# A change to a kernel

A Trainium2 kernel in raw Bass. Each change is traced through the code before it is run; then its result is given, and at the end why.

## The inputs

From the reference program:

~~~python
D_MODEL = 2048
BATCH = 1
SEQ = 256
DEPTH = 1
HEAD_DIM = 64
Q_BLOCK = 128
RMS_EPS = 1e-6
MASK_VALUE = -1e30
ALIBI_MAX_EXP = 8.0
FOX_HEADS = 7
NSA_HEADS = 8
NSA_KV_GROUPS = 2
NSA_CMP_LEN = 32
NSA_CMP_STRIDE = 16
NSA_SEL_BLOCK = 64
NSA_TOP_N = 16
NSA_WINDOW = 512
NSA_FORCE_SCORE = 1e4
DIL_CONFIGS = ((128, 1), (512, 4), (2048, 16))
DIL_HEADS_PER_GROUP = 3
DIL_HEADS = DIL_HEADS_PER_GROUP * len(DIL_CONFIGS)
DIFF_HEADS = 4
DIFF_QK_DIM = 64
DIFF_V_DIM = 2 * DIFF_QK_DIM
MIX_WIDTH = (FOX_HEADS + NSA_HEADS + DIL_HEADS) * HEAD_DIM + DIFF_HEADS * DIFF_V_DIM
D_FF = ((8 * D_MODEL + 3 * 256 - 1) // (3 * 256)) * 256
NSA_KV = NSA_KV_GROUPS * HEAD_DIM
N_IN = sum(w for _, w in IN_SPLITS)
CHUNK = 64
N_MEM = 256
NORM_EPS = 1e-6
NEG_INF = -1e30
A_HEADS = 8
A_HEAD_DIM = 128
A_WIDTH = A_HEADS * A_HEAD_DIM
A_LEFT_CHUNKS = 8
A_BAND = (A_LEFT_CHUNKS + 1) * CHUNK
REL_CLIP = 128
B_HEADS = 16
B_HEAD_DIM = 64
B_WIDTH = B_HEADS * B_HEAD_DIM
DECAY_LORA = 64
def setup_inputs(seed=0):
    out = dict(first_inputs(seed))
    for name, value in second_inputs(seed + 1).items():
        if name != "x":
            out[name + "_2"] = value
    return out
def setup_inputs(seed=0):
    import zlib
    import numpy as np
    out = dict(_drawn_inputs(seed))
    spreads = {}
    factors = {'norm_mix_g': 8.0,
     'norm_ffn_g': 7.757,
     'fox_f_bias': 3.138,
     'nsa_cmp_pos': 6.67,
     'diff_lambda': 3.861,
     'diff_subln_g': 8.0,
     'a_q_g_2': 8.0,
     'a_k_g_2': 8.0,
     'b_mu_w_2': 64.0,
     'b_k_k_2': 64.0,
     'b_k_a_2': 11.862,
     'b_ln_b_2': 22.434,
     'mem_norm_g_2': 8.0,
     'c_q_g_2': 8.0,
     'c_k_g_2': 8.0,
     'a_rel_bias_2': 8.0,
     'b_w2_2': 5.679,
     'b_ln_w_2': 4.788}
    for name, (base, spread) in spreads.items():
        noise = np.random.default_rng([zlib.crc32(name.encode()), seed]).standard_normal(out[name].shape)
        drawn = base * np.exp(spread * noise) if base else spread * noise
        out[name] = jnp.asarray(drawn.astype(out[name].dtype))
    for name, factor in factors.items():
        out[name] = (out[name] * factor).astype(out[name].dtype)
    return out
~~~

## The kernel

This version passes the check below. Parts that the changes do not touch are left out, as marked.

~~~python
import concourse.bass as bass
from concourse import mybir
from contextlib import ExitStack
import numpy as np
P = 128
SEQ = 256
TT = SEQ // P
D = 2048
KT = D // P
DH = 64
FOX, NSA, DIL, DIFF = 7, 8, 9, 4
N_CMP = 15
CMP_LEN, CMP_STRIDE = 32, 16
D_FF = 5632
KF = D_FF // P
CH = 512
LOAD = KT * CH
# ... lines 18 to 25 left out
N_ADA, N_EARLY, N_MID = 24, 8, 12
PLAN = {}
def plan_loads():
    at = 0
# ... lines 30 to 32 left out
        PLAN[name] = (at, n)
        at += n
    return at
N_LOADS = plan_loads()
CONST = {}
def place(table, *items):
    at = 0
# ... lines 40 to 43 left out
N_CONST = place(CONST, ("ident", 128), ("ones", 128), ("tri", 128), ("valid", 2))
N_ALIBI, N_DIL = 8, 9
N_TAB = N_ALIBI + N_DIL + 1
TAB_W = 3 * P
VEC = {}
N_VEC = place(VEC, ("c", 16), ("ada_b", 96), ("norm_mix", 16), ("norm_ffn", 16), ("norm_2", 16), ("mem_norm", 16),
# ... lines 50 to 60 left out
UNIT_ORDER = [(qt, p) for qt, g in GROUP_SEQ for p in GROUPS[g]]
N_ATT = len(UNIT_ORDER)
UNIT = LOAD // 4
# ... lines 64 to 69 left out
W_IN_ORDER = (7, 8, 0, 1, 4, 5, 2, 9, 10, 11, 3, 6)
N_DENSE = 8
# ... lines 72 to 128 left out
        first, first_low = (at_mm[v, 0], at_mm[v, 8]) if v < end else (len(order) - 1, len(order) - 1)
        for half in range(2):
# ... lines 131 to 140 left out
HOSTED = 4 * N_DENSE
HOSTED_LOADS = W_IN_ORDER[N_DENSE:]
# ... lines 143 to 146 left out
def plan_hosted():
# ... lines 148 to 163 left out
    for v in range(HOSTED + 2, LAST_HOSTED + 2):
        n = at_mm[v - 2, PER_UNIT - 1]
        first, first_low = (at_mm[v, 0], at_mm[v, 8]) if v < LAST_HOSTED else (N_STEPS - 1, N_STEPS - 1)
        for half in range(2):
            high[min(n + half, first)].append((v, half))
            low[min(n + 1 + half, first_low)].append((v, half))
    evict = [[] for _ in range(N_STEPS)]
    for k, (i, q, of) in enumerate(HOSTED_UNITS):
        if q == of - 1:
            for m in range(TT):
# ... lines 174 to 183 stand in the diff
        n = 2 * t + j
        return N_ALIBI + N_DIL if n < FOX else N_ALIBI + n - FOX
    if kind == "diff":
        return 2 * t + 1
# ... lines 188 to 194 left out
def constants():
    c = np.zeros((P, N_CONST), np.float32)
    a, n = CONST["ident"]; c[:, a:a + n] = np.eye(P)
# ... lines 198 to 203 left out
    tabs = np.zeros((N_TAB, SEQ, SEQ), np.float32)
    for i in range(N_ALIBI):
        tabs[i] = np.where(dist >= 0, -np.float32(2.0 ** (-(i + 1))) * dist, NEG)
# ... lines 207 to 235 left out
    at, r = 0, {}
# ... lines 237 to 250 left out
def take(w, columns):
    padded = np.concatenate([w, np.zeros((w.shape[0], 1), w.dtype)], 1)
    return padded[:, columns]
class Steps:
    def __init__(self, engine, semaphore, start=0):
        self.engine, self.semaphore, self.n = engine, semaphore, start
# ... lines 257 to 262 left out
def hybrid_blocks(nc, A, out):
    ctx = ExitStack()
    with ctx:
# ... lines 266 to 271 left out
        Wb = sb("weights", 2, LOAD)
        xT = sb("xT", KT, SEQ)
        h = sb("h", TT, D)
        xn = sb("xn", TT, D)
        arena = sb("arena", 22000)
        cst = sb("cst", N_CONST)
        misc = sb("misc", 870)
        psum = ctx.enter_context(nc.psum_tensor("psum", [P, 8, CH], F32))
        ACC, TRB, OB = 0, 4, 6
# ... lines 281 to 283 left out
        ident, ones, tri = const("ident"), const("ones"), const("tri")
# ... lines 285 to 290 left out
        early = arena[:, 12288:12288 + LOAD].rearrange("p (b k) -> p b k", k=D)
        C_MOVED = 20
        qk = arena[:, 0:8192].rearrange("p (t s) -> p t s", s=SEQ)
        tm = arena[:, 8192:12288].rearrange("p (m n) -> p m n", m=TT)
        tabs = arena[:, 12288:12288 + N_TAB * TAB_W].rearrange("p (t w) -> p t w", w=TAB_W)
        at = 12288 + N_TAB * TAB_W
# ... lines 297 to 301 left out
        cmp_w1 = xn[:].rearrange("p m n -> p (m n)").rearrange("p (v l e) -> p v l e", v=2, l=CMP_LEN)
        o = xn
        vec = sb("vec", 16 + 96 + 64 + FOX + 256 + 128 + 64 + 128)
        def v_(name):
            a, n = VEC[name]
            return vec[:, a:a + n]
        g_row = arena[:, 14336:14336 + D]
        xT_flat = xT[:].rearrange("p k s -> p (k s)")
        g_row2 = xT_flat[:, 2048:4096]
        g_dram = nc.dram_tensor("g_kept", (2, D), F32, kind="Internal").ap()
        g_tmp2 = xn[:].rearrange("p m n -> p (m n)")[:, 0:1024].rearrange("p (m n) -> p m n", m=TT)
        g_tmp = arena[:, 16384:16384 + 1024].rearrange("p (m n) -> p m n", m=TT)
        def parts(name, byte, *shape):
            return nc.alloc_sbuf_tensor_at(name, [P, *shape], F32R, offset=byte)
        FFN_U, DOWN_U = unit_of(PLAN["ffn"][0]), unit_of(PLAN["down"][0])
        DOWN_K = KF // 4
        LO_A = 40
        h_hi = parts("h_high", at_byte["arena"], KF, SEQ)
        h_lo_a = parts("h_low_a", at_byte["arena"] + 4 * KF * SEQ, LO_A, SEQ)
        h_lo_b = parts("h_low_b", at_byte["xn"] + 4 * 3072, KF - LO_A, SEQ)
        def h_low(k):
# ... lines 323 to 344 stand in the diff
        stat, rstd = small(2), small(2)
        sums = small(2 * NPAIR * TT).rearrange("p (m i) -> p m i", m=TT)
        nmax = small(2 * NPAIR * TT).rearrange("p (m i) -> p m i", m=TT)
# ... lines 348 to 358 left out
        root_bias = fac[:, 0, 20:22]
        final_col = sums[:, 0, 0:KT]
        early_row, junk = Wb[:, 1, 2 * UNIT:3 * UNIT], Wb[:, 1, 3 * UNIT:3 * UNIT + 1024].rearrange("p (m n) -> p m n", m=TT)
# ... lines 362 to 390 left out
        s_ = S
# ... lines 392 to 402 left out
        def tokens(at, n=W3):
# ... lines 404 to 409 left out
        mem_x, mem_out = tokens(0, D), tokens(8192, D)
# ... lines 411 to 570 left out
        def act_block2(act, copy, final_squares, rounds, high, split_transposes, woven):
# ... lines 572 to 584 left out
            def unit_exps(n, qt, t, from_psum):
# ... lines 586 to 588 left out
                for j in range(2):
                    nk = SEQ if from_psum else P * (qt + 1)
                    src = psum[:, SB + n % 2, j * SEQ:(j + 1) * SEQ] if from_psum else prob2[:, n % 2, j, 0:nk]
                    A_(prob2[:, n % 2, j, 0:nk], src, ACT.Exp, bias=nmax[:, qt, 2 * t + j:2 * t + j + 1],
                       accum_out=sums[:, qt, 2 * t + j:2 * t + j + 1]).then_inc(s_["exps"], 1)
# ... lines 594 to 1098 left out
        def dve_block2(dve, step, scale_columns, split_transposes, z_rounds, low, low_half):
# ... lines 1100 to 1539 left out
            def w_o_residual(nb):
                c = slice(nb * CH, (nb + 1) * CH)
                s = nb % 2
                if nb == 3:
                    for m in range(TT):
                        if m == 0:
                            dve.wait_ge(s_["row_done"], 3)
                        else:
                            dve.wait_ge(s_["unit_done"], N_UNITS)
                        V.tensor_tensor(h[:, m, c], h[:, m, c], psum[:, 2 * s + m], ALU.add).then_inc(s_["x2_done"], 1)
                    return
                dve.wait_ge(s_["unit_done"], unit_of(PLAN["w_o"][0] + nb, 3) + 1)
                V.tensor_tensor(h[:, :, c], h[:, :, c], psum[:, 2 * s:2 * s + 2], ALU.add).then_inc(s_["x2_done"], 1)
                if nb < 2:
                    dve.wait_ge(s_["x2_done"], nb + 1)
                    V.tensor_copy(small0[:, 0:1], cst[:, 0:1]).then_inc(s_["acc_free"], 1)
# ... lines 1556 to 1570 left out
        def _(sp):
            sp.dma_start(vec[:], A["vec"][:, 0:vec.shape[1]]).then_inc(s_["vec_in"], 16)
            sp.dma_start(cst[:], A["const"]).then_inc(s_["const_in"], 16)
            sp.dma_start(mem_x[:, 1], A["mem"][P:SEQ]).then_inc(s_["mem_in1"], 16)
            for u in range(16):
                if u >= RING:
                    sp.wait_ge(s_["mem_done"], u - RING + 1)
                src = A["loads"][PLAN["mem"][0] + u // 4][:, u % 4 * UNIT:(u % 4 + 1) * UNIT]
                sp.dma_start(ring[:, u % RING], src).then_inc(s_[f"mem_unit{u % RING}"], 16)
            for g in range(N_UNITS):
                if g < RING:
                    sp.wait_ge(s_["mem_done"], 16 - RING + g + 1)
                else:
                    sp.wait_ge(s_["unit_done"], g - RING + 1)
                if g == LORA:
                    src = A["lora_w"].rearrange("p k n -> p (k n)")
                else:
                    load, q = source_of(g)
                    src = A["loads"][load][:, q * UNIT:(q + 1) * UNIT]
# ... lines 1590 to 1595 left out
            for m in range(TT):
                sp.wait_ge(s_["x2_done"], 4 + m)
                sp.dma_start(stored[:, m, 3 * CH:4 * CH], h[:, m, 3 * CH:4 * CH]).then_inc(s_["out_stored"], 16)
            sp.wait_ge(s_["out_stored"], 80)
# ... lines 1600 to 1608 stand in the diff
            for i, (n, b) in enumerate(EARLY):
                if i == 9:
                    pool.dma_start(h[:], A["x"].rearrange("(m p) n -> p m n", p=P)).then_inc(s_["x_in"], 16)
                if i >= 4:
                    pool.wait_ge(s_["early_used"], i - 3)
                pool.dma_start(early[:, i % 4], A["ada_early"][n, b // 2][:, b % 2 * D:(b % 2 + 1) * D])\
                    .then_inc(s_[f"ada_in{i % 4}"], 16)
            def g_save(n):
                pool.dma_start(g_dram[n].rearrange("(k p) -> p k", p=P), mod[:, (32, 80)[n]:(32, 80)[n] + KT],
                               allow_slow_non_contiguous=True).then_inc(s_["g_kept"], 16)
# ... lines 1619 to 1665 stand in the diff
            pool_block2(pool)
        @block.scalar
        def _(act):
            step = Steps(act, s_["act_step"])
            rounds = [0]
            def copy(out_, in_, scale=1.0):
                return nc.scalar.activation(out_, in_, ACT.Copy, scale=scale)
            def square_sums(src, n):
                for m in range(TT):
                    nc.scalar.activation(xn[:, m], src[:, m], ACT.Square, accum_out=stat[:, m:m + 1])\
                      .then_inc(s_["stat_ready"], 1)
                act.wait_ge(s_["root_ready"], 2 * n + 1)
                nc.scalar.activation(rstd[:], stat[:], ACT.Sqrt).then_inc(s_["root_ready"], 1)
            def read_transposes(n_tiles, scale=None, bias=None, dst=None, factor=1.0):
                dst = xT if dst is None else dst
                for r in range(n_tiles // 2):
                    bank = TRB + rounds[0] % 2
                    rounds[0] += 1
                    act.wait_ge(s_["tr_ready"], rounds[0])
# ... lines 1685 to 1695 left out
            def high(g):
                act.wait_ge(UNIT_IN[g % RING], 16 * (g // RING + 1))
                if g >= 2:
                    act.wait_ge(s_["unit_done"], g - 1)
                copy(unit_hi[:, g % 2], ring[:, g % RING]).then_inc(s_["unit_high"], 1)
            def split_transposes(n_tiles, dst, scale=None, bias=None, first=0):
                for r in range(first // 2, (first + n_tiles) // 2):
                    bank = TRB + rounds[0] % 2
                    rounds[0] += 1
                    act.wait_ge(s_["tr_ready"], rounds[0])
# ... lines 1706 to 1723 left out
            def square_part(src, out_, a, nb, parts=range(TT)):
                for m in parts:
                    nc.scalar.activation(out_[:, m], src[:, m], ACT.Square, accum_out=squares[:, m, a, nb:nb + 1])\
                      .then_inc(s_["stat_ready"], 1)
            def mixer_squares(nb):
                c = slice(nb * CH, (nb + 1) * CH)
                for m in range(TT):
                    act.wait_ge(s_["h_ready"], nb + 1 + (nb == 3 and m))
                    nc.scalar.activation(xn[:, m, c], h[:, m, c], ACT.Square, accum_out=squares[:, m, 0, nb:nb + 1])\
                      .then_inc(s_["stat_ready"], 1)
            def final_squares(nb):
                if nb:
                    act.wait_ge(s_["stat_ready"], 12 + 4 * nb)
# ... lines 1737 to 1748 left out
            for i in range(2):
                copy(small0[:, i:i + 1], cst[:, 0:1]).then_inc(s_["acc_free"], 1)
            act.wait_ge(s_["vec_in"], 16)
# ... lines 1752 to 1760 stand in the diff
                copy(mem_out[:, :, i * CH:(i + 1) * CH], psum[:, 2 * (i % 2):2 * (i % 2) + 2])\
                    .then_inc(s_["acc_free"], 1)
            read_mem(0)
            act.wait_ge(s_["x_in"], 16)
# ... lines 1765 to 1775 stand in the diff
            split_quarter(0)
            split_quarter(1)
            high(0)
# ... lines 1779 to 1786 left out
            def projected(pos):
                i = W_IN_ORDER[pos]
                act.wait_ge(s_["unit_done"], pos + 7 if pos < 2 else 4 * pos + 4)
                src = psum[:, 2 * (pos % 2):2 * (pos % 2) + 2]
                if i < 8:
                    copy(qk[:, 4 * i:4 * i + 4], src.rearrange("p b (c s) -> p (b c) s", s=SEQ),
# ... lines 1793 to 1796 left out
                copy(tm[:, :, (i - 8) * CH:(i - 7) * CH], src).then_inc(s_["acc_free"], 1)
            for pos in range(2, N_DENSE):
                for q in range(4):
# ... lines 1800 to 1808 left out
                    if (pos, q) == (3, 0):
                        act.wait_ge(s_["cmp_hidden"], 1)
# ... lines 1811 to 1821 left out
                    if (pos, q) == (5, 0):
                        act.wait_ge(s_["crow_sum"], 1)
                        copy(crow, psum[0:FOX, TRB, 0:SEQ], scale=-1.0).then_inc(s_["crow_ready"], 1)
# ... lines 1825 to 1827 left out
                        copy(kcT[:], psum[:, OB, 0:N_CMP]).then_inc(s_["kc_ready"], 1)
# ... lines 1829 to 1833 left out
            def exps(n):
                qt, p = UNIT_ORDER[n]
                nk = keys(n)
                act.wait_ge(s_["scored"], n + 1)
                for j in range(2):
                    nc.scalar.activation(prob[:, n % 2, j, 0:nk], prob[:, n % 2, j, 0:nk], ACT.Exp,
                                         bias=nmax[:, qt, 2 * p + j:2 * p + j + 1],
                                         accum_out=sums[:, qt, 2 * p + j:2 * p + j + 1]).then_inc(s_["exps"], 1)
            def read_probT(n):
                nk = keys(n)
                act.wait_ge(s_["pt_sum"], n + 1)
# ... lines 1845 to 1848 left out
                copy(probT(n)[0:rows_, :, 0:w],
                     psum[0:rows_, TRB].rearrange("p (j k) -> p j k", j=2)[:, :, 0:w]).then_inc(s_["pt_ready"], 1)
            def diff_root(qt):
                act.wait_ge(s_["diff_in"], 2 * qt + 1)
                nc.scalar.activation(diff_ss[:, qt], diff_ss[:, qt], ACT.Sqrt).then_inc(s_["diff_in"], 1)
            def hosted_high(g, half):
                if half == 0:
                    act.wait_ge(UNIT_IN[g % RING], 16 * (g // RING + 1))
                    act.wait_ge(s_["unit_done"], g - 1)
                c = slice(half * UNIT // 2, (half + 1) * UNIT // 2)
                copy(unit_hi[:, g % 2, c], ring[:, g % RING, c]).then_inc(s_["unit_high" if half else "hosted_half"], 1)
            def hosted_read(i, m, g):
                if m == 0:
                    act.wait_ge(s_["hosted_done"], i + 1)
                else:
                    act.wait_ge(s_["unit_done"], g + 1)
# ... lines 1865 to 1871 stand in the diff
                    copy(tm[:, m, (load - 8) * CH:(load - 8) * CH + w], src[:, 0:w]).then_inc(s_["hosted_free"], 1)
                else:
                    copy(qk[:, 4 * load + 2 * m:4 * load + 2 * m + 2], src.rearrange("p (c s) -> p c s", s=SEQ),
                         scale=DH ** -0.5 if load < 4 else 1.0).then_inc(s_["hosted_free"], 1)
            def bank_round(r, bank):
                rounds[0] += 1
                act.wait_ge(s_["tr_ready"], rounds[0])
                copy(z_hi[:, 2 * r:2 * r + 2], psum[:, bank].rearrange("p (k s) -> p k s", k=2)).then_inc(s_["z_split"], 1)
            for n in range(N_STEPS):
                if 2 <= n < N_ATT + 2:
# ... lines 1882 to 1884 left out
                if n < N_ATT:
# ... lines 1886 to 1894 left out
                if n in FD_ROUNDS:
                    act.wait_ge(s_["unit_done"], unit_of(PLAN["w_in"][0] + HOSTED_LOADS[-1], FD_ROUNDS.index(n) // 2) + 1)
# ... lines 1897 to 1909 left out
            act.wait_ge(s_["root_ready"], 5)
            nc.scalar.activation(rstd[:], stat[:], ACT.Sqrt).then_inc(s_["root_ready"], 1)
# ... lines 1912 to 1914 left out
            for v in range(END1 - FFN_U):
                i, u = divmod(v, 8)
                if i < 11 and u == 6:
                    act.wait_ge(s_["unit_done"], FFN_U + 8 * i + 4)
# ... lines 1919 to 1930 left out
        def _(pe):
# ... lines 1932 to 1945 left out
            def unit(g, k0, bank, first, last, x_hi_, x_lo_, width=CH, before_low=None, by_rows=False):
# ... lines 1947 to 1962 left out
                ins.then_inc(s_["unit_done"], 1)
            def unit_features(g, k0, bank, first, last):
# ... lines 1965 to 1975 left out
                ins.then_inc(s_["unit_done"], 1)
            def woven(src, ready, first):
                before = rounds[0]
                def transposed(q):
                    ready(q)
                    transposes(src, KT // 4, q * KT // 4)
# ... lines 1982 to 1986 left out
                for q in range(4):
                    pe.wait_ge(s_["z_split"], before - KT // 2 + 2 * q + 2)
# ... lines 1989 to 1991 left out
            def split_product(name, first=0, count=None):
                base, n = PLAN[name]
                for i in range(first, first + (n - first if count is None else count)):
                    pe.wait_ge(s_["acc_free"], FIRST_ACC[name] + i + 1)
                    for q in range(4):
# ... lines 1997 to 2004 stand in the diff
                if q == 0:
                    pe.wait_ge(s_["acc_free"], FIRST_ACC["mem"] + i + 1)
                pe.wait_ge(s_[f"mem_unit{u % RING}"], 16 * (u // RING + 1))
# ... lines 2008 to 2012 left out
            for u in range(16):
# ... lines 2014 to 2016 left out
                if u < 2:
                    transposes(xn, KT // 4, 8 + 4 * u)
                if u == 11:
                    pe.wait_ge(s_["norm_ready"], 4)
                if u in (11, 13, 15):
                    transposes(xn, KT // 4, 2 * (u - 11))
            def cmp_hidden():
                pe.wait_ge(s_["w1_in"], 32)
# ... lines 2025 to 2031 left out
                ins.then_inc(s_["cmp_hidden"], 1)
            base, acc = PLAN["w_in"][0], FIRST_ACC["w_in"]
            for q in range(4):
                if q == 0:
                    pe.wait_ge(s_["acc_free"], acc + 1)
                pe.wait_ge(s_["tr_free"], KT // 2 + 2 * q + 2)
# ... lines 2038 to 2043 left out
            for pos in range(2, N_DENSE):
                pe.wait_ge(s_["acc_free"], acc + pos + 1)
                for q in range(4):
# ... lines 2047 to 2052 left out
                    if (pos, q) == (4, 1):
                        pe.wait_ge(s_["logf_ready"], 1)
                        row = psum[0:FOX, TRB]
# ... lines 2056 to 2058 left out
                        col = psum[:, TRB, SEQ:SEQ + TT * FOX].rearrange("p (m i) -> p m i", m=TT)
# ... lines 2060 to 2071 left out
            def scores(n):
# ... lines 2073 to 2086 left out
                for j in range(2):
                    r = slice(j * DH, j * DH + DH)
                    key = kcT[r, :] if kind == "cmp" else qk[r, k, 0:nk]
# ... lines 2090 to 2245 left out
        def _(dve):
            step = Steps(dve, s_["dve_step"])
            V = nc.vector
            def rms(n, width=D):
                dve.wait_ge(s_["stat_ready"], 2 * n + 2)
                V.tensor_scalar(stat[:], stat[:], 1.0 / width, EPS, ALU.mult, ALU.add)\
                    .then_inc(s_["root_ready"], 1)
                dve.wait_ge(s_["root_ready"], 2 * n + 2)
                step(V.reciprocal(rstd[:], rstd[:]))
                step.wait()
            def scale_columns(src, by):
                for c in range(4):
                    for m in range(TT):
                        cs = slice(c * CH, (c + 1) * CH)
                        V.tensor_scalar(xn[:, m, cs], src[:, m, cs], by[:, m:m + 1], None, ALU.mult)\
                            .then_inc(s_["norm_ready"], 1)
            def scale_tokens(src):
                for m in range(TT):
                    V.tensor_scalar(xn[:, m], src[:, m], rstd[:, m:m + 1], None, ALU.mult)\
                        .then_inc(s_["norm_ready"], 1)
# ... lines 2266 to 2295 left out
                V.tensor_tensor(ring_lo[:, g % RING], ring[:, g % RING], unit_hi[:, g % 2].bitcast(F32), ALU.subtract)\
                    .then_inc(s_["unit_low"], 1)
            bias_at = VEC["ada_b"][0]
# ... lines 2299 to 2323 stand in the diff
                                            lam[:, i:i + 1]))
# ... lines 2325 to 2336 stand in the diff
                    scale_tokens(h)
                if i % 8 == 7:
                    mixer_scale(i // 8)
                if i in (22, 25, 28):
                    dve.wait_ge(s_["mod_ready"], (i - 22) // 3 + 1)
                    split_affine(mod[:, 0:16], 4 * (i - 22) // 3)
# ... lines 2343 to 2349 left out
            split_affine(mod[:, 0:16], 12)
# ... lines 2351 to 2357 left out
            def fox_logits():
                dve.wait_ge(s_["acc_free"], acc + 4)
                a = VEC["fox_b"][0]
                step(V.tensor_tensor(fz[:], tm[:, :, V_FOXF:V_FOXF + FOX],
                                     vec[:, a:a + FOX].unsqueeze(1).broadcast_to([P, TT, FOX]), ALU.add)); step.wait()
# ... lines 2363 to 2369 left out
            def blocks():
                dve.wait_ge(s_["acc_free"], acc + 3)
                pos = v_("cmp_pos").rearrange("p (v l) -> p v l", v=2)
                for v, tile in ((0, CMPK), (1, CMPV)):
                    chunks = qk[:, tile].rearrange("p (c r) -> p r c", r=CMP_STRIDE)
                    for half in range(2):
                        ls = slice(half * CMP_STRIDE, (half + 1) * CMP_STRIDE)
                        V.tensor_tensor(blk[:, v, ls], chunks[:, :, half:half + N_CMP],
                                        pos[:, v, ls].unsqueeze(2).broadcast_to([P, CMP_STRIDE, N_CMP]), ALU.add)\
# ... lines 2379 to 2390 left out
            for pos in range(2, N_DENSE):
                for q in range(4):
                    slot = 4 * (pos - 2) + q
# ... lines 2394 to 2401 stand in the diff
                qt, p = UNIT_ORDER[n]
                kind, t, _, _ = PAIRS[p]
                nk = keys(n)
                if kind != "fd" or 2 * t >= FOX:
                    return
                mask = tabs[:, N_TAB - 1, 0:P] if qt == 0 else tabs[:, N_TAB - 1, P:P + nk]
# ... lines 2408 to 2411 left out
            def score(n):
# ... lines 2413 to 2416 left out
                if n >= 2:
                    dve.wait_ge(s_["pt_sum"], n - 1)
                elif n == 0:
                    dve.wait_ge(s_["tabs_in0"], 80)
                if (qt, p) == (0, GROUPS[2][0]):
                    dve.wait_ge(s_["tabs_in1"], 16)
# ... lines 2423 to 2434 left out
                V.tensor_scalar(nmax[:, qt, 2 * p:2 * p + 2], nmax[:, qt, 2 * p:2 * p + 2], -1.0, None, ALU.mult)\
                    .then_inc(s_["scored"], 1)
# ... lines 2437 to 2440 left out
            def dil_top(qt):
                m9 = nmax[:, qt, FOX:16].rearrange("p (g j) -> p j g", g=3)
                dve.wait_ge(s_["scored"], DIL_AT[qt] + 1)
# ... lines 2444 to 2448 left out
            def finish(G):
# ... lines 2450 to 2492 left out
                c0 = 1536 + (g - 5) * 256
# ... lines 2494 to 2515 left out
            def hosted_low(g, half):
                dve.wait_ge(s_["unit_high"] if half else s_["hosted_half"], g + 1 if half else g - (HOSTED + 2) + 1)
# ... lines 2518 to 2527 left out
            def o_made():
                step.wait()
                V.tensor_copy(small0[:, 0:1], cst[:, 0:1]).then_inc(s_["o_ready"], 1)
            for n in range(N_ATT + 4):
                if n < N_ATT:
# ... lines 2533 to 2547 left out
                        o_made()
                if n in FD_ROUNDS:
                    bank_round(FD_ROUNDS.index(n), FILL_BANKS[2])
# ... lines 2551 to 2560 stand in the diff
            def w_out_residual(nb):
                if nb < 3:
                    dve.wait_ge(s_["unit_done"], unit_of(PLAN["w_out"][0] + nb, 2 if nb < 2 else 3) + 1)
# ... lines 2564 to 2567 left out
                row = g_row[:, c].unsqueeze(1).broadcast_to([P, TT, CH])
                if nb == 3:
                    for m in range(TT):
                        if m == 0:
                            dve.wait_ge(s_["row_done"], 1)
                        else:
                            dve.wait_ge(s_["unit_done"], FFN_U)
# ... lines 2575 to 2586 left out
                step(V.tensor_tensor(tmp, tmp, row, ALU.mult)); step.wait()
                V.tensor_tensor(h[:, :, c], h[:, :, c], tmp, ALU.add).then_inc(s_["h_ready"], 1)
                dve.wait_ge(s_["h_ready"], nb + 1)
            def first_half_residual(nb):
                c = slice(nb * CH, nb * CH + CH)
                tmp = fd_part[nb]
                step(V.tensor_tensor(tmp, tmp, g_row[:, c].unsqueeze(1).broadcast_to([P, TT, CH]), ALU.mult)); step.wait()
                step(V.tensor_tensor(h[:, :, c], h[:, :, c], tmp, ALU.add)); step.wait()
            def residual(nb):
# ... lines 2596 to 2598 left out
                row = g_row2[:, c].unsqueeze(1).broadcast_to([P, TT, CH])
                V.tensor_tensor(g_tmp2, psum[:, 2 * s:2 * s + 2], row, ALU.mult).then_inc(s_["acc_free"], 1)
# ... lines 2601 to 2623 left out
            V.tensor_scalar(stat[:], stat[:], 1.0 / D, EPS, ALU.mult, ALU.add).then_inc(s_["root_ready"], 1)
            dve.wait_ge(s_["root_ready"], 6)
            step(V.reciprocal(rstd[:], rstd[:])); step.wait()
            scale_columns(h, rstd)
            def down_residual(nb):
                dve.wait_ge(s_["g_row_in"], 32)
                if nb < 3:
                    dve.wait_ge(s_["unit_done"], DOWN_U + (nb + 1) * DOWN_K)
                if nb:
                    dve.wait_ge(s_["stat_ready"], 12 + 4 * nb)
                c = slice(nb * CH, nb * CH + CH)
                dve.wait_ge(s_["row_early"], 16)
                if nb == 3:
                    for m in range(TT):
                        if m == 0:
                            dve.wait_ge(s_["row_done"], 2)
                        else:
                            dve.wait_ge(s_["unit_done"], END1)
# ... lines 2642 to 2653 left out
                V.tensor_tensor(g_tmp2, h[:, :, c], early_row[:, c].unsqueeze(1).broadcast_to([P, TT, CH]), ALU.mult)\
                    .then_inc(s_["hg_ready"], 1)
            for q in range(4):
                split_affine(mod[:, 48:64], 4 * q)
# ... lines 2658 to 2662 left out
            for v in range(END1 - FFN_U):
# ... lines 2664 to 2666 left out
                if 1 <= i <= 11 and u == 1:
                    dve.wait_ge(s_["unit_done"], FFN_U + 8 * i)
                    dve.wait_ge(s_["acc_free"], acc + 2 * i + 1)
                    dve.wait_ge(s_["tr_ready"], R_FFN + 2 * (i - 1))
                    V.tensor_tensor(gu, silu_g.rearrange("p (m n) -> p m n", m=TT), psum[:, 2:4], ALU.mult)\
                        .then_inc(s_["acc_free"], 1)
                if 1 <= i <= 11 and u == 5:
                    split_transposes(4, h_hi[:, 4 * (i - 1):4 * i], h_low(4 * (i - 1)))
# ... lines 2675 to 2683 stand in the diff
            down_residual(3)
            dve_block2(dve, step, scale_columns, split_transposes, z_rounds, low, low_half)
    return nc
def layout(inputs):
    f = {k: np.asarray(v) for k, v in inputs.items()}
    one = {k: (v[0] if v.ndim and v.shape[0] == 1 else v) for k, v in f.items()}
    loads = np.zeros((N_LOADS, P, LOAD), np.float32)
    def put(name, w, first=0):
        t = tiles(w)
        loads[PLAN[name][0] + first:PLAN[name][0] + first + len(t), :, :t.shape[2]] = t
    ada = tiles(one["ada_w"])
    early = ada[:N_EARLY].reshape(N_EARLY, P, 2, LOAD // 2).transpose(0, 2, 1, 3)
    loads[PLAN["ada_b"][0]:PLAN["ada_b"][0] + PLAN["ada_b"][1]] = ada[N_EARLY:]
    put("w_in", take(one["w_in"], w_in_columns()))
    put("w_out", one["w_out"][w_out_rows()])
    fa, _ = PLAN["ffn"]
    loads[fa:fa + 22:2] = tiles(one["ffn_w_gate"])
    loads[fa + 1:fa + 22:2] = tiles(one["ffn_w_up"])
    da, _ = PLAN["down"]
    down = tiles(one["ffn_w_down"]).reshape(4, P, KF, CH)
    for nb in range(4):
        for part in range(3):
            piece = down[nb, :, part * KT:(part + 1) * KT].reshape(P, -1)
            loads[da + 3 * nb + part, :, :piece.shape[1]] = piece
    block2_layout(one, loads, put)
    const, tabs = constants()
    vec = np.zeros((P, N_VEC), np.float32)
    def vput(name, a):
        at, n = VEC[name]
# ... lines 2713 to 2739 left out
    at = PLAN["ups"][0]
# ... lines 2741 to 2764 left out
def kernel(**inputs):
# ... lines 2766 to 2769 left out
    A = {k: nc.dram_tensor(f"in_{k}", v.shape, F32, kind="ExternalInput").ap() for k, v in arrays.items()}
# ... lines 2771 to 2774 left out
~~~

## The check

Each version is built for the chip and then run in the instruction-level simulator with its race detector on. The run must end, and the outputs must be finite and agree with the reference within bounds. A version can fail by a data race, a semaphore race, a deadlock, NaN or inf, wrong values, a read of memory that it has not written, or a refusal by the build. The simulator fills memory that was never written with NaN and refuses most reads of bytes that still belong to an earlier tile. The race detector takes semaphore waits and drains, with what follows from them, as order. Queue order serves between TensorE's matmuls and transposes, except in the row-tile case below; on another engine it does not order a compute instruction's write after an earlier compute instruction's read, whatever the distance. It also counts as data races, when nothing orders them, two engines on one PSUM bank and 32-partition quadrant, reads included; two matmuls from different row tiles of one tiling mode into one bank and quadrant; and two Pool instructions in which different Q7 cores both read or both write the same 16 partitions, the cores being counted from each operand's start partition. A wait on an engine's compute instruction covers its earlier compute instructions. Most reads of SBUF or PSUM bytes last written under another tensor's name are refused, padding included.

## Change 1, to the kernel above

~~~diff
--- before.py
+++ after.py
@@ -174,10 +174,25 @@
                 evict[min(at_mm[HOSTED + k, 12 * m + 11] + m, N_STEPS - 1)].append((i, m, HOSTED + k))
     return parts, high, low, evict
 HOSTED_PE, HOSTED_HIGH, HOSTED_LOW, HOSTED_EVICT = plan_hosted()
-SLOT_PIECE = [range(k * 56 // 23, (k + 1) * 56 // 23) for k in range(23)] + [range(0)]
+N_WHOLE = 23
 EARLY = [(n, b) for q in range(4) for n in (q, 4 + q) for b in range(4)]
-MID_AT = ([*range(0, 8)] + [*range(9, 17)] + [*range(18, 26)] + [*range(27, 35)] + [*range(36, 44)])
-MID_PIECE = {n: 56 + k for k, n in enumerate(MID_AT)}
+MID_PIECE = {n: 2 * N_WHOLE + n for n in range(8 * N_MID - 2 * N_WHOLE)}
+WHOLE_SLOT = [b % 3 for b in range(N_WHOLE - 1)] + [2]
+def plan_lanes():
+    lanes, used = {}, [0] * 4
+    def take(key, lane):
+        used[lane] += 1
+        lanes[key] = (f"ada_in{lane}", 16 * used[lane])
+    for i in range(len(EARLY)):
+        take(("early", i), i % 4)
+    for b in range(N_WHOLE):
+        take(("whole", b), WHOLE_SLOT[b])
+    for i in range(2 * N_WHOLE, 8 * N_MID):
+        take(("half", i), (1, 3, 0)[i % 3])
+    for i in range(8 * N_MID, 8 * (N_ADA - N_EARLY)):
+        take(("half", i), 2)
+    return lanes
+LANES = plan_lanes()
 FD_ROUNDS = (26, 27, 28, 29)
 def table_of(kind, t, j):
     if kind == "fd":
@@ -323,22 +338,18 @@
             return h_lo_a[:, k:k + 4] if k < LO_A else h_lo_b[:, k - LO_A:k - LO_A + 4]
         xn_flat = xn[:].rearrange("p m n -> p (m n)")
         silu_g, gu = xn_flat[:, 0:1024], xn_flat[:, 1024:2048].rearrange("p (m n) -> p m n", m=TT)
-        def ada_piece(i):
-            if i < 72:
-                at = arena[:, 12288 + i % 3 * 1024:12288 + (i % 3 + 1) * 1024]
-            elif i < 88:
-                at = arena[:, (0, 1024, 4096)[i % 3]:(1024, 2048, 5120)[i % 3]]
-            elif i < 8 * N_MID:
-                at = (xT_flat[:, 3072:4096], Wb[:, 1, 3 * UNIT:3 * UNIT + 1024], Wb[:, 1, 3 * UNIT + 1024:4 * UNIT])[i % 3]
-            else:
-                at = xn_flat[:, 2048:3072]
-            return at
-        c_start = xT_flat[:, 0:D]
+        whole_at = (arena[:, 12288:12288 + D], arena[:, 12288 + D:12288 + 2 * D], h[:, 1])
+        mid_at = (h[:, 1, 1024:2048], arena[:, 20736:20736 + 1024], h[:, 1, 0:1024])
+        def half_at(i):
+            return mid_at[i % 3] if i < 8 * N_MID else xn_flat[:, 2048:3072]
+        def whole_before(b):
+            return max(j for j in range(b) if WHOLE_SLOT[j] == WHOLE_SLOT[b])
+        c_start, c_lines = xT_flat[:, 0:D], xT_flat[0:KT, D:D + P]
         c_dram = nc.dram_tensor("c_kept", (1, D), F32, kind="Internal").ap()
-        def c_row(i):
-            return h[:, 0] if i < 8 * N_MID else arena[:, 19456:19456 + D]
+        c_mid, c_late = h[:, 0], arena[:, 19456:19456 + D]
         N_PIECES = 8 * (N_ADA - N_EARLY)
         N_LATE = N_PIECES - 8 * N_MID
+        USED_MID = 8 * N_MID - N_WHOLE
         PIECE_AT = {4 + i * 68 // N_LATE: 8 * N_MID + i for i in range(N_LATE)}
         R_FFN = 4 * (KT // 2)
         c_act, mod, scale_col = small(16), small(96), small(16)
@@ -1600,9 +1611,8 @@
         @block.gpsimd
         def _(pool):
             pool.dma_start(mem_x[:, 0], A["mem"][0:P]).then_inc(s_["mem_in"], 16)
-            pool.wait_ge(s_["c_row"], 1)
-            pool.dma_start(c_dram[0].rearrange("(k p) -> p k", p=P), c_act[:], allow_slow_non_contiguous=True)\
-                .then_inc(s_["c_kept"], 16)
+            pool.wait_ge(s_["c_row"], 3)
+            pool.dma_start(c_dram[0].rearrange("(k p) -> k p", p=P), c_lines).then_inc(s_["c_kept"], 16)
             pool.wait_ge(s_["c_kept"], 16)
             pool.dma_start(c_start, c_dram.broadcast_to([P, D])).then_inc(s_["c_kept"], 16)
             pool.wait_ge(s_["mem_in1"], 16)
@@ -1619,47 +1629,61 @@
             def g_load(n):
                 pool.wait_ge(s_["g_kept"], 16 * n + 16)
                 pool.dma_start((g_row, g_row2)[n], g_dram[n:n + 1].broadcast_to([P, D])).then_inc(s_["g_row_in"], 16)
-            def piece(i):
+            def whole(b):
+                src = A["loads"][PLAN["ada_b"][0] + b // 4][:, (b % 4) * D:(b % 4 + 1) * D]
+                pool.dma_start(whole_at[WHOLE_SLOT[b]], src).then_inc(s_[LANES["whole", b][0]], 16)
+            def half(i):
                 src = A["loads"][PLAN["ada_b"][0] + i // 8][:, (i % 8) * 2 * CH:(i % 8 + 1) * 2 * CH]
-                pool.dma_start(ada_piece(i), src).then_inc(s_[f"ada_in{i % 3}"], 16)
+                pool.dma_start(half_at(i), src).then_inc(s_[LANES["half", i][0]], 16)
+            def tables(c):
+                nc.gpsimd.dma_start(arena[:, 12288 + cuts[c]:12288 + cuts[c + 1]], A["tabs"][:, cuts[c]:cuts[c + 1]])\
+                    .then_inc(s_["tabs_in0"], 16)
             n_tabs = A["tabs"].shape[1]
             a = N_ALIBI * TAB_W
             cuts = [a + i * TAB_W * 2 for i in range(5)] + [n_tabs]
-            pool.wait_ge(s_["early_used"], len(EARLY))
-            for i in range(3):
-                piece(i)
+            for b in range(2):
+                pool.wait_ge(s_["early_used"], len(EARLY) - 3 + b)
+                whole(b)
+            pool.wait_ge(s_["norm_ready"], 4)
+            whole(2)
             pool.wait_ge(s_["acc_free"], FIRST_ACC["mem"] + 4 + 2)
             pool.dma_start(mem_dram, arena[:, 8192:8192 + TT * D]).then_inc(s_["mem_saved"], 16)
             pool.wait_ge(s_["tr_ready"], 16)
-            for i in range(3, N_PIECES):
-                if i in (3, 5):
-                    half = (i - 3) // 2
-                    nc.gpsimd.dma_start(cmp_w1[half * DH:half * DH + DH], A["cmp_w1"]).then_inc(s_["w1_in"], 16)
-                if i >= 20 and i % 6 == 2 and i <= 44:
-                    c0, c1 = cuts[(i - 20) // 6], cuts[(i - 20) // 6 + 1]
-                    nc.gpsimd.dma_start(arena[:, 12288 + c0:12288 + c1], A["tabs"][:, c0:c1]).then_inc(s_["tabs_in0"], 16)
-                if i == 74:
-                    pool.wait_ge(s_["piece_used"], 72)
-                    nc.gpsimd.dma_start(arena[:, 12288:12288 + a], A["tabs"][:, 0:a]).then_inc(s_["tabs_in1"], 16)
-                if i == 72:
-                    pool.wait_ge(s_["scored"], 16)
-                if i == 88:
-                    pool.wait_ge(s_["piece_used"], 86)
-                    pool.wait_ge(s_["unit_done"], HOSTED + 4 * len(HOSTED_LOADS))
-                elif i >= 8 * N_MID:
-                    pool.wait_ge(s_["piece_used"], i)
-                else:
-                    pool.wait_ge(s_["piece_used"], i - 2)
-                if i == 8 * N_MID:
-                    g_save(0)
-                    pool.dma_start(h[:, 0], A["x"][0:P]).then_inc(s_["x_back"], 16)
-                    pool.wait_ge(s_["scored"], N_ATT)
-                    g_load(0)
-                    pool.wait_ge(s_["pt_sum"], N_ATT)
-                    pool.dma_start(arena[:, 19456:19456 + D], c_dram.broadcast_to([P, D])).then_inc(s_["c_kept"], 16)
-                    pool.wait_ge(s_["tr_ready"], R_FFN)
-                piece(i)
-            pool.wait_ge(s_["piece_used"], N_PIECES)
+            for v in range(2):
+                nc.gpsimd.dma_start(cmp_w1[v * DH:v * DH + DH], A["cmp_w1"]).then_inc(s_["w1_in"], 16)
+            for b in range(3, N_WHOLE):
+                pool.wait_ge(s_["piece_used"], whole_before(b) + 1)
+                whole(b)
+                if b in (9, 12, 15):
+                    if b == 9:
+                        pool.wait_ge(s_["early_used"], len(EARLY))
+                    tables(b // 3 - 1)
+                if b == N_WHOLE - 2:
+                    pool.wait_ge(s_["piece_used"], 20)
+                    tables(0)
+                    tables(1)
+            pool.wait_ge(s_["cmp_hidden"], 1)
+            half(2 * N_WHOLE)
+            pool.wait_ge(s_["piece_used"], N_WHOLE - 1)
+            nc.gpsimd.dma_start(arena[:, 12288:12288 + a], A["tabs"][:, 0:a]).then_inc(s_["tabs_in1"], 16)
+            g_save(0)
+            pool.wait_ge(s_["piece_used"], N_WHOLE)
+            for i in range(2 * N_WHOLE + 1, 8 * N_MID):
+                if i >= 2 * N_WHOLE + 3:
+                    pool.wait_ge(s_["piece_used"], N_WHOLE + i - 2 * N_WHOLE - 2)
+                half(i)
+            pool.wait_ge(s_["piece_used"], USED_MID)
+            pool.dma_start(h[:], A["x"].rearrange("(m p) n -> p m n", p=P)).then_inc(s_["x_back"], 16)
+            pool.wait_ge(s_["scored"], N_ATT)
+            g_load(0)
+            pool.wait_ge(s_["pt_sum"], N_ATT)
+            pool.dma_start(arena[:, 19456:19456 + D], c_dram.broadcast_to([P, D])).then_inc(s_["c_kept"], 16)
+            pool.wait_ge(s_["tr_ready"], R_FFN)
+            for k in range(N_LATE):
+                if k:
+                    pool.wait_ge(s_["piece_used"], USED_MID + k)
+                half(8 * N_MID + k)
+            pool.wait_ge(s_["piece_used"], USED_MID + N_LATE)
             g_save(1)
             pool.wait_ge(s_["unit_done"], DOWN_U)
             g_load(1)
@@ -1752,9 +1776,11 @@
             nc.scalar.activation(c_act[:], v_("c"), ACT.Tanh, scale=0.5).then_inc(s_["c_exp"], 1)
             act.wait_ge(s_["lam_in"], 1)
             nc.scalar.activation(lam[:, 0:2], lam[:, 0:2], ACT.Exp).then_inc(s_["lam_exp"], 1)
+            step(nc.scalar.activation(root_bias[:, 0:1], cst[:, 0:1], ACT.Sqrt))
             act.wait_ge(s_["mem_in"], 16)
-            act.wait_ge(s_["mem_in1"], 16)
-            square_sums(mem_x, 0)
+            nc.scalar.activation(xn[:, 0], mem_x[:, 0], ACT.Square, accum_out=stat[:, 0:1]).then_inc(s_["stat_ready"], 1)
+            act.wait_ge(s_["root_ready"], 1)
+            nc.scalar.activation(rstd[:], stat[:], ACT.Sqrt).then_inc(s_["root_ready"], 1)
             read_transposes(KT, v_("mem_norm"), dst=memT)
             def read_mem(i):
                 act.wait_ge(s_["mem_done"], 4 * i + 4)
@@ -1765,11 +1791,11 @@
             square_sums(h, 1)
             read_mem(1)
             act.wait_ge(s_["norm_ready"], 4)
-            copy(h[:, 0], c_start).then_inc(s_["c_row"], 1)
+            copy(c_mid, c_start).then_inc(s_["c_row"], 1)
             read_mem(2)
             base, acc = PLAN["w_in"][0], FIRST_ACC["w_in"]
             act.wait_ge(s_["early_used"], C_MOVED)
-            act.wait_ge(s_["c_row"], 2)
+            act.wait_ge(s_["c_row"], 4)
             def split_quarter(q):
                 act.wait_ge(s_["mod_ready"], q + 1)
                 split_transposes(KT // 4, z_hi, scale_col, mod[:, 0:16], first=4 * q)
@@ -1865,7 +1891,6 @@
                 src = psum[:, FILL_BANKS[(2 * i + m) % 3]]
                 load = HOSTED_LOADS[i] if i < len(HOSTED_LOADS) else None
                 if load is None:
-                    act.wait_ge(s_["piece_used"], 88)
                     copy(fd_part[i - len(HOSTED_LOADS)][:, m], src).then_inc(s_["hosted_free"], 1)
                 elif load >= 8:
                     w = W_IN_USED if load == 11 else CH
@@ -1997,8 +2022,11 @@
                         g = unit_of(base + i, q)
                         unit(g, 4 * q, 2 * (i % 2), q == 0, q == 3, z_hi, z_lo, by_rows=(g == N_UNITS - 1))
             pe.wait_ge(s_["const_in"], 16)
+            pe.wait_ge(s_["c_row"], 1)
+            nc.tensor.transpose(psum[0:KT, ACC, 0:P], c_act[:], ident).then_inc(s_["c_row"], 1)
             pe.wait_ge(s_["norm_ready"], 2)
             transposes(xn, KT // 2)
+            pe.wait_ge(s_["c_row"], 3)
             def mem_unit(u):
                 i, q = divmod(u, 4)
                 w = ring[:, u % RING].rearrange("p (k n) -> p k n", n=CH)
@@ -2299,25 +2327,34 @@
             def ada_early(i):
                 n, b = EARLY[i]
                 col = 4 * n + b
-                dve.wait_ge(s_[f"ada_in{i % 4}"], 16 * (i // 4 + 1))
-                V.tensor_tensor_reduce(early[:, i % 4], early[:, i % 4], c_start if i < C_MOVED else h[:, 0], 1.0,
+                dve.wait_ge(s_[LANES["early", i][0]], LANES["early", i][1])
+                V.tensor_tensor_reduce(early[:, i % 4], early[:, i % 4], c_start if i < C_MOVED else c_mid, 1.0,
                                        vec[:, bias_at + col:bias_at + col + 1], ALU.mult, ALU.add, mod[:, col:col + 1])\
                     .then_inc(s_["early_used"], 1)
             def mixer_scale(q):
                 dve.wait_ge(s_["early_used"], 8 * q + 8)
                 V.scalar_tensor_tensor(scale_col[:, 4 * q:4 * q + 4], mod[:, 16 + 4 * q:20 + 4 * q], 1.0,
                                        v_("norm_mix")[:, 4 * q:4 * q + 4], ALU.add, ALU.mult).then_inc(s_["mod_ready"], 1)
-            def ada_pieces(i):
-                dve.wait_ge(s_[f"ada_in{i % 3}"], 16 * (len(EARLY) // 4 + i // 3 + 1))
+            def whole(b):
+                col = 4 * N_EARLY + b
+                dve.wait_ge(s_[LANES["whole", b][0]], LANES["whole", b][1])
+                at = whole_at[WHOLE_SLOT[b]]
+                V.tensor_tensor_reduce(at, at, c_mid, 1.0, vec[:, bias_at + col:bias_at + col + 1], ALU.mult, ALU.add,
+                                       mod[:, col:col + 1]).then_inc(s_["piece_used"], 1)
+            def half_piece(i):
+                dve.wait_ge(s_[LANES["half", i][0]], LANES["half", i][1])
                 half, col = i % 2, 4 * N_EARLY + i // 2
                 if half:
-                    dve.wait_ge(s_["piece_used"], i)
+                    dve.wait_ge(s_["piece_used"], i - N_WHOLE)
+                at, row = half_at(i), c_mid if i < 8 * N_MID else c_late
                 first = mod[:, col:col + 1] if half else vec[:, bias_at + col:bias_at + col + 1]
-                V.tensor_tensor_reduce(ada_piece(i), ada_piece(i), c_row(i)[:, half * 1024:(half + 1) * 1024], 1.0, first,
+                V.tensor_tensor_reduce(at, at, row[:, half * 1024:(half + 1) * 1024], 1.0, first,
                                        ALU.mult, ALU.add, mod[:, col:col + 1]).then_inc(s_["piece_used"], 1)
             dve.wait_ge(s_["c_exp"], 1)
             step(V.tensor_scalar(c_act[:], c_act[:], 0.5, 0.5, ALU.mult, ALU.add)); step.wait()
             V.tensor_tensor(c_act[:], c_act[:], v_("c"), ALU.mult).then_inc(s_["c_row"], 1)
+            dve.wait_ge(s_["c_row"], 2)
+            V.tensor_copy(c_lines, psum[0:KT, ACC, 0:P]).then_inc(s_["c_row"], 1)
             lv = v_("lam").rearrange("p (i d) -> p i d", i=4)
             for i in range(2):
                 step(V.tensor_tensor_reduce(lv[:, 2 * i], lv[:, 2 * i], lv[:, 2 * i + 1], 1.0, 0.0, ALU.mult, ALU.add,
@@ -2325,12 +2362,15 @@
             step.wait()
             V.tensor_copy(lam[:, 3:4], lam[:, 0:1]).then_inc(s_["lam_in"], 1)
             V.tensor_scalar(v_("subln"), v_("subln"), 1.0 - LAM_INIT, None, ALU.mult).then_inc(s_["subln_ready"], 1)
+            dve.wait_ge(s_["mem_in1"], 16)
+            V.tensor_tensor_reduce(xn[:, 1], mem_x[:, 1], mem_x[:, 1], 1.0, 0.0, ALU.mult, ALU.add, stat[:, 1:2])\
+                .then_inc(s_["stat_ready"], 1)
             rms(0)
             scale_tokens(mem_x)
             dve.wait_ge(s_["c_kept"], 32)
             for i in range(len(EARLY)):
                 if i == C_MOVED:
-                    dve.wait_ge(s_["c_row"], 2)
+                    dve.wait_ge(s_["c_row"], 4)
                 ada_early(i)
                 if i == 11:
                     rms(1)
@@ -2394,8 +2434,8 @@
                     low(4 * pos + q)
                     if (pos, q) in beside:
                         beside[pos, q]()
-                    for i in SLOT_PIECE[slot]:
-                        ada_pieces(i)
+                    if slot < N_WHOLE:
+                        whole(slot)
             low(HOSTED)
             low(HOSTED + 1)
             def fox_table(n):
@@ -2551,10 +2591,10 @@
                 if n == N_ATT + 2:
                     split_transposes(KT // 4, z_hi, z_lo, first=12)
                 if n in MID_PIECE:
-                    ada_pieces(MID_PIECE[n])
+                    half_piece(MID_PIECE[n])
                 if n + 1 < N_ATT:
                     fox_table(n + 1)
-            dve.wait_ge(s_["piece_used"], 8 * N_MID)
+            dve.wait_ge(s_["piece_used"], USED_MID)
             dve.wait_ge(s_["x_back"], 16)
             V.scalar_tensor_tensor(scale_col[:], mod[:, 64:80], 1.0, v_("norm_ffn"), ALU.add, ALU.mult)\
                 .then_inc(s_["mod_ready"], 1)
@@ -2675,9 +2715,9 @@
                 if v == 4:
                     dve.wait_ge(s_["c_kept"], 48)
                 if v in PIECE_AT:
-                    ada_pieces(PIECE_AT[v])
+                    half_piece(PIECE_AT[v])
                 if v == max(PIECE_AT) + 1:
-                    dve.wait_ge(s_["piece_used"], N_PIECES)
+                    dve.wait_ge(s_["piece_used"], USED_MID + N_LATE)
                 nb, k = divmod(FFN_U + v - DOWN_U, DOWN_K)
                 if nb > 0 and k == 1:
                     down_residual(nb - 1)
~~~

### Trace

Step 1. The hunks in order.
- Plans: `SLOT_PIECE` and `MID_AT` go; `N_WHOLE`, `WHOLE_SLOT` and `LANES` arrive, touching `ada_in0..3`.
- Buffers: `whole_at` (arena 12288 and 14336, `h[:, 1]`), `mid_at`, `c_lines`, `c_mid`, `c_late`, `USED_MID`.
- Pool: `c_row` wait 3, a store from `c_lines`, then a rewritten load sequence with `piece_used`, `early_used`, `norm_ready`, `tabs_in0/1`, `x_back`.
- ACT: a Sqrt into `root_bias`, squares of only `mem_x[:, 0]`, `c_row` wait 4, `piece_used` 88 wait removed.
- PE: a transpose of `c_act` into bank ACC, `c_row` waits 1 and 3.
- DVE: lane waits, `whole`, `half_piece`, the copy to `c_lines`, the square of `mem_x[:, 1]`, new counts.

Step 2. Does `c_row` count correctly? DVE's multiply gives 1, the PE transpose 2, the DVE `tensor_copy(c_lines, ...)` 3, ACT's `copy(c_mid, c_start)` 4. PE waits 1, DVE 2, Pool and PE 3, ACT and DVE 4. The last increment sits behind `norm_ready` 4, which DVE raises only after its own `c_kept` 32 wait, hence after 3. Every count has one meaning, and there is no cycle.

Step 3. Is the transpose legal? `c_act` is [128,16], so the output is [16,128] at `psum[0:KT, ACC, 0:P]`, 512 bytes in one bank. DVE reads PSUM and writes SBUF on partitions 0-15. `mem_unit` matmuls into ACC come after `pe.wait_ge(s_["c_row"], 3)`. `c_lines[k, p]` equals `c_act[p, k]`, so `"(k p) -> k p"` stores the same row as before. Columns 2048-2175 of `xT_flat` do not meet `c_start` at 0-2047. This closes.

Step 4. Do the split squares race? ACT writes `xn[:, 0]` and `stat[:, 0:1]` after `mem_in`; DVE writes `xn[:, 1]` and `stat[:, 1:2]` after `mem_in1`. `rms(0)` waits `stat_ready` 2. ACT's next increment of that semaphore comes after `root_ready` 1, which `rms(0)` raises, so the two increments are exactly these. ACT's Sqrt reads both columns after `root_ready` 1. `scale_tokens(mem_x)` overwrites `xn` after both squares have finished. The Sqrt of `cst[:, 0:1]` is finite, since that column is an identity column; whether `const_in` was awaited by ACT is in left-out lines.

Step 5. First trips of the new Pool loads, for buffers. `early` slot 0 is arena 12288-14335 and slot 1 is 14336-16383. Whole(0) waits `early_used` 29, so early 28 (slot 0) was consumed. Whole(1) waits 30, so early 29 (slot 1) was consumed. Whole(2) writes `h[:, 1]` after `norm_ready` 4, when `scale_tokens(h)` has read it, and ACT's squares preceded that. The bytes are safe in all three.

Step 6. The same three, for semaphores. `take(("early", i), i % 4)` puts early 2, 6, ..., 26, 30 on `ada_in2`; early 30 gets target 16 * 8 = 128. `take(("whole", b), WHOLE_SLOT[b])` puts whole(2) on `ada_in2` with target 144. Is early 30's DMA complete when whole(2) is issued?
Pool issues early 30 after `early_used` 27 and early 31 after 28. Then `pool.wait_ge(s_["early_used"], len(EARLY) - 3 + b)` gives 29 and 30. `early_used` 30 means DVE finished early 0 to 29. Nothing there says that early 30 has landed, and `norm_ready` 4 was reached after DVE's trip i = 11, long before. So whole(2) may start with early 30 still in flight, both incrementing `ada_in2`.
DVE's trip 30 waits `ada_in2` >= 128. The base is 112 after early 26. The missing 16 can come from a mix, for example 10 from early 30's engines and 6 from whole(2)'s. DMA bandwidth and descriptors in the Trainium skill states that the 16 engines finish independently, that two DMAs in flight on one semaphore can satisfy a wait early, and that Pool queue order gives no completion order. The wait then guards `early[:, 2]`, which early 30 may still be writing.

Step 7. Do lanes 0 and 1 show the same? Whole(0) uses `ada_in0`, whose last early user is 28, consumed by count 29. Whole(1) uses `ada_in1`, last early user 29, consumed by 30. Both are guarded; the missing count for lane 2 would be 31. The removed line `pool.wait_ge(s_["early_used"], len(EARLY))` used to cover all of them. It reappears only at b == 9.

Step 8. Later lane reuse. Whole(3) waits `piece_used` 1, whole(4) 2, whole(5) 3. Whole(21) takes slot 0 after 19; whole(22) takes slot 2, whose predecessor is 20, after 21. Half 46 is on lane 3, last used by early 31, which is consumed by then because Pool has seen later pieces. Half 47 goes to lane 0 and half 48 to lane 1, both after `piece_used` 23. Half 49 (lane 3) waits 24, which is half 46's count. Half 95 waits 70, the count of half 92, its predecessor on the same lane. Late halves on lane 2 run one at a time. All are guarded.

Step 9. Tables. With a = 3072, tables(2), (3), (4) cover arena 16896-19439, above both whole slots, after `early_used` 32. Tables(0) and (1) cover 15360-16895 and overlap slot 1, whose last user is b = 19; the wait is 20. The final table piece covers 12288-15359 and slot 0's last user is b = 21; the wait is 22. The five `tabs_in0` increments total 80, as DVE expects.

Step 10. Piece counts. 23 wholes plus halves 46 to 95 make 73 = `USED_MID`. Half 47 waits 24 and half 97 waits 74, each the matching first half. `g_save(0)` needs columns 32-47, wholes 0-15, inside the 22 awaited. `MID_PIECE` needs trips 0 to 49; N_ATT is in left-out lines. Some of what else lies in arena 20736-21759 is also left out, with `cmp_hidden` as the guard seen. `x_back` rewrites all of `h` after 73, so `c_mid` and the pieces are finished.

Step 11. Weighing. The finding is lane 2 in step 6: DVE's wait for early 30 at 128 can be met partly by whole(2)'s increments. It is missing order on every build, whatever the actual timing, and it is met before any later piece. A data race on `early[:, 2]` is its consequence; the semaphore is the first thing at fault. The remaining doubt is whether the detector regards two DMAs on the Pool queue as ordered, which the cited rules deny. The forecast is a semaphore race on `ada_in2`.

Verdict before the run: it fails with a semaphore race (chance of passing: 14 in 100).

### Result

The version failed with a semaphore race.

~~~text
SemaphoreRace: DVE (I-17908) waits for semaphore $127 ada_in2 >= 128, which can be met by Pool (I-899) (incremented it to 128) and also by Pool (I-907) (incremented it to 144): on hardware the wait may pass after either.
~~~

## Trying a fix

Step 6 found this fault: the wait for `ada_in2` >= 128 is trip 30 of `ada_early`, Pool I-899 is early 30, and Pool I-907, which reaches 144, is `whole(2)`. `early_used` 31, the count from step 7, must precede it.

~~~diff
--- before.py
+++ after.py
@@ -1645,4 +1645,5 @@
                 pool.wait_ge(s_["early_used"], len(EARLY) - 3 + b)
                 whole(b)
+            pool.wait_ge(s_["early_used"], len(EARLY) - 1)
             pool.wait_ge(s_["norm_ready"], 4)
             whole(2)
~~~

`early_used` 31 is raised by the trip that waited for `ada_in2` 128, so the increment to 144 is ordered after that wait. Early 30 and 31 are already queued, and no printed line makes trip 30 need a later Pool load, so a deadlock is unlikely. Lanes 0, 1 and 3 are guarded as printed. The remaining risk is a hidden fault in left-out uses of arena 20736 to 21759 or of `h`. Chance of passing: 68 in 100.

The patched version passed the check.

The pass confirms that `early_used` 31, the smallest count that contains trip 30, cures the fault. The patched version was not run on a chip. It gives up any overlap of `whole(2)` with early 30's transfer, and Pool's `mem_dram` store and first `cmp_w1` loads stand behind the same wait. No other printed lane needs this mend. The wait need not be on `early_used`, as "must precede it" above suggests: a Pool wait for `ada_in2` 128 before `whole(2)` would by the rule also do, since the increment to 144 would then come after the increments that trip 30's wait counts; that variant was not run. The pass does not show what left-out lines keep in arena 20736 to 21759.

## Why change 1 failed

The deciding rule is in the DMA page of the Trainium skill: two DMAs in flight that share a semaphore can let a wait pass early, since up to 16 engines finish independently. A chip could therefore let DVE read `early[:, 2]` before it has fully landed; not run there. In the code before the change, `pool.wait_ge(s_["early_used"], len(EARLY))` preceded every piece.

The trace in hindsight. Step 6 decided it, and step 7 correctly found lanes 0 and 1 guarded and named 31 as the missing count. The result settles the doubt of step 11: the checker does not take the Pool queue alone as ordering two DMAs' increments of one semaphore. Steps 4 (`const_in` on ACT) and 10 (N_ATT, arena 20736) rested on left-out lines; the patched version's pass speaks for them in the simulator only.

To carry over. When DMA loads are spread over semaphores by a new lane table, check for each lane that the first load of the new kind is issued only after the consumer has passed its wait for that lane's last old load, or after all the increments which that wait counts have arrived, and compute that count separately for every lane.
